# A change to a kernel

A Trainium2 kernel in raw Bass. Each change is traced through the code before it is run; then its result is given, and at the end why.

## The inputs

From the reference program:

~~~python
D_MODEL = 1024
BATCH = 1
SEQ = 256
DEPTH = 1
HEAD_DIM = D_MODEL // 16
N_FOX_HEADS = 8
N_MOBA_HEADS = 8
FOX_WIDTH = N_FOX_HEADS * HEAD_DIM
MOBA_WIDTH = N_MOBA_HEADS * HEAD_DIM
IN_COLS = 3 * FOX_WIDTH + N_FOX_HEADS + 3 * MOBA_WIDTH + 2 * D_MODEL
Q_BLOCK = 128
MOBA_BLOCK = 256
MOBA_TOPK = 3
MOBA_Q_CHUNK = 32
PEER_HEADS = 8
PEER_N_KEYS = 128
PEER_N_EXPERTS = PEER_N_KEYS * PEER_N_KEYS
PEER_TOPK = 16
PEER_QUERY_DIM = 256
PEER_HALF = PEER_QUERY_DIM // 2
PEER_TOKEN_CHUNK = 128
EPS = 1e-6
NEG = -1e30
kernel_name = "hybrid_fox_moba_peer_adaln_block"
_drawn_inputs = setup_inputs
def setup_inputs(seed: int = 0) -> dict:
    key = jax.random.key(seed)
    ks = jax.random.split(key, 20)
    D = D_MODEL
    nrm = lambda k, shape, s: jax.random.normal(k, shape, jnp.float32) * s
    return {
        "x": nrm(ks[0], (BATCH, SEQ, D), 1.0),
        "c": nrm(ks[1], (BATCH, D), 1.0),
        "w_ada": nrm(ks[2], (DEPTH, D, 6 * D), D ** -0.5),
        "b_ada": nrm(ks[3], (DEPTH, 6 * D), 0.02),
        "norm1_g": 1.0 + nrm(ks[4], (DEPTH, D), 0.05),
        "w_in": nrm(ks[5], (DEPTH, D, IN_COLS), D ** -0.5),
        "b_fgate": jnp.linspace(1.0, 4.0, N_FOX_HEADS, dtype=jnp.float32)[None, :] + nrm(ks[6], (DEPTH, N_FOX_HEADS), 0.1),
        "fox_q_g": 1.0 + nrm(ks[7], (DEPTH, HEAD_DIM), 0.05),
        "fox_k_g": 1.0 + nrm(ks[8], (DEPTH, HEAD_DIM), 0.05),
        "moba_q_g": 1.0 + nrm(ks[9], (DEPTH, HEAD_DIM), 0.05),
        "moba_k_g": 1.0 + nrm(ks[10], (DEPTH, HEAD_DIM), 0.05),
        "w_up_fox": nrm(ks[11], (DEPTH, FOX_WIDTH, D), FOX_WIDTH ** -0.5),
        "w_up_moba": nrm(ks[12], (DEPTH, MOBA_WIDTH, D), MOBA_WIDTH ** -0.5),
        "w_out": nrm(ks[13], (DEPTH, D, D), D ** -0.5),
        "norm2_g": 1.0 + nrm(ks[14], (DEPTH, D), 0.05),
        "w_peer_q": nrm(ks[15], (DEPTH, D, PEER_HEADS * PEER_QUERY_DIM), D ** -0.5),
        "peer_sub_keys": nrm(ks[16], (DEPTH, PEER_HEADS, 2, PEER_N_KEYS, PEER_HALF), PEER_HALF ** -0.5),
        "peer_u": nrm(ks[17], (DEPTH, PEER_N_EXPERTS, D), D ** -0.5),
        "peer_v": nrm(ks[18], (DEPTH, PEER_N_EXPERTS, D), (PEER_HEADS * PEER_TOPK) ** -0.5),
    }
def setup_inputs(seed=0):
    import zlib
    import numpy as np
    out = dict(_drawn_inputs(seed))
    spreads = {}
    factors = {'b_ada': 3.555,
     'norm1_g': 3.81,
     'fox_q_g': 8.0,
     'fox_k_g': 8.0,
     'moba_q_g': 8.0,
     'moba_k_g': 8.0,
     'norm2_g': 7.963}
    for name, (base, spread) in spreads.items():
        noise = np.random.default_rng([zlib.crc32(name.encode()), seed]).standard_normal(out[name].shape)
        drawn = base * np.exp(spread * noise) if base else spread * noise
        out[name] = jnp.asarray(drawn.astype(out[name].dtype))
    for name, factor in factors.items():
        out[name] = (out[name] * factor).astype(out[name].dtype)
    return out
~~~

## The kernel

This version passes the check below. Parts that the changes do not touch are left out, as marked.

~~~python
import math
from contextlib import ExitStack
import concourse.bass as bass
from concourse import mybir
F32 = mybir.dt.float32
F32R = mybir.dt.float32r
U32 = mybir.dt.uint32
I32 = mybir.dt.int32
ALU = mybir.AluOpType
ACT = mybir.ActivationFunctionType
AX_X = mybir.AxisListType.X
P = 128
EPS = 1e-6
NEG = -1e30
HD = 64
HEADS = 8
TOPK = 16
LISTS = 2 * HEADS
WIDE = 4
# ... lines 20 to 27 stand in the diff
QA, VA, KA, QB, KB, VB = range(6)
QK = (QA, KA, QB, KB)
NZ_QKV = 6
STEPS = HEADS + 3
NZ = 10
# ... lines 33 to 40 stand in the diff
ROWS = 2 * HEADS * TOPK
GROUPS = [[(0, 1), (1, 1), (2, 2), (4, 2), (6, 2)], [(0, 2), (2, 2), (4, 2), (6, 2)]]
SLOT = {
    "h2T1": 0,
    "queries": ((None, None, 1, 2, 7, 8, 14, 15), (4, 5, 10, 11, 17, 18, 24, 25)),
    "keys": ((None, 0, 4, 10, 18), (30, 38, 46, 54)),
    "pairs": ((None, 1, 6, 12, 20), (32, 40, 48, 56)),
# ... lines 48 to 54 stand in the diff
    for n in range(ROWS):
        while waiting and waiting[0][1] <= n:
            order.insert(0, waiting.pop(0)[0]) if n else order.append(waiting.pop(0)[0])
        name = order.pop(0)
        order.append(name)
        table.append((name, fills.get(name, 0), last.get(name)))
        fills[name] = fills.get(name, 0) + 1
        last[name] = n
# ... lines 63 to 68 left out
    return [m - 1, m] if m % 2 == 1 else []
def z_order(tiles):
    items = []
    behind = []
# ... lines 73 to 86 stand in the diff
    items = [("xT", t, h) for t in range(tiles) for h in range(2)]
    items.append("ada_cols")
    items += [key for key in z_order(tiles) if key[0] != "qkT"]
    for t in range(tiles):
# ... lines 91 to 121 left out
def block_kernel(nc, x, small, b_ada, b_fgate, ada_t, in_t, up_t, out_t, peer_t, keys_t, peer_uv, out):
    T, D = x.shape[1], x.shape[2]
    TILES = T // P
    KD = D // P
    HALF = D // 2
    NG = TILES * HEADS
    GW = HEADS * HD
    slopes = [2.0 ** (-8.0 * (h + 1) / HEADS) for h in range(HEADS)]
# ... lines 130 to 138 stand in the diff
    table = plan_buffers()
    with ExitStack() as ctx:
        def sb(name, shape, dt=F32):
            return ctx.enter_context(nc.sbuf_tensor(name, shape, dt))
        def sem(name):
            return ctx.enter_context(nc.semaphore(name))
        ring = sb("ring", [P, NW, KD, 512])
        qkT = sb("qkT", [P, 4, 4, T])
        v_sb = sb("v_sb", [P, TILES, 2, GW])
        with ExitStack() as first:
            def sb_first(name, shape):
                return first.enter_context(nc.sbuf_tensor(name, shape, F32R))
            hT_hi = sb_first("hT_hi", [P, KD, T])
            hT_lo = sb_first("hT_lo", [P, KD, T])
            w_hi = sb_first("w_hi", [P, NHI, 512])
            w_lo = sb_first("w_lo", [P, NLO, 512])
# ... lines 155 to 164 left out
        score = sb("score", [P, NS, T])
        pT = sb("pT", [P, 2, TILES, P])
        tmp = sb("tmp", [P, 2, 512])
        flat = score[:].rearrange("p a n -> p (a n)")
        qn = flat.rearrange("p (a n) -> p a n", n=512)
# ... lines 170 to 181 left out
        gain = sm[:, 72:76]
        wf = sm[:, 76:140].rearrange("p (k h) -> p k h", h=HEADS)
        group_no = {(t, n): n + t * len(GROUPS[0]) for t in range(TILES) for n in range(len(GROUPS[t]))}
        silu = sb("silu", [P, KD])
# ... lines 186 to 192 stand in the diff
        ones = sb("ones", [P, P])
        mask = sb("mask", [P, T])
        dist = sb("dist", [P, T])
        iota_i = sb("iota_i", [P, TOPK], I32)
        iota_f = sb("iota_f", [P, TOPK])
        ss = sb("ss", [P, TILES * HEADS])
        sq4 = sb("sq4", [P, 4])
        root_of_one = sb("root_of_one", [P, 1])
        nrm = sb("nrm", [P, 4, TILES * HEADS])
        mx = sb("mx", [P, 2, HEADS])
        rsum = sb("rsum", [P, 2, HEADS])
# ... lines 204 to 214 left out
        ps_y = ctx.enter_context(nc.psum_tensor("ps_y", [P, D], F32))
# ... lines 216 to 233 left out
        s_chunk = [sem(f"chunk_landed{n}") for n in range(NW)]
# ... lines 235 to 241 left out
        s_gate = sem("gate_product_ready")
        s_gz = sem("gate_logits_ready")
# ... lines 244 to 247 left out
        s_item = sem("psum_item_ready")
# ... lines 249 to 251 left out
        s_sq = sem("squares_ready")
# ... lines 253 to 257 left out
        s_fone = sem("one_plus_exp_ready")
        s_fln = sem("log_ready")
        s_F = sem("F_ready")
# ... lines 261 to 266 stand in the diff
        s_h_hi = sem("hT_hi_ready")
        s_h_lo = sem("hT_lo_ready")
        s_turned = sem("q_or_k_turned")
        s_turned_read = sem("q_or_k_in_sbuf")
        s_w_hi = sem("weights_hi_ready")
        s_w_lo = sem("weights_lo_ready")
        s_w_used = sem("weight_block_multiplied")
# ... lines 274 to 291 left out
        def bank(key):
            if key in turned_no:
                n = turned_no[key] % 2
                return ps_y[:, n * 512:(n + 1) * 512]
            return banks[plan[key] % NB]
        def await_item(eng, key):
            if key in turned_no:
                eng.wait_ge(s_turned, turned_no[key] + 1)
            else:
                eng.wait_ge(s_item, plan[key] + 1)
        def read(ins, key):
            return ins.then_inc(s_turned_read if key in turned_no else s_bank[plan[key] % NB], 1)
        def await_read(eng, key):
            if key in turned_no:
                eng.wait_ge(s_turned_read, turned_no[key] + 1)
            else:
                eng.wait_ge(s_bank[plan[key] % NB], plan[key] // NB + 1)
        def await_chunk_read(eng, n):
            what, m = chunks[n]
            if what == "ada" and m < ADA_FIRST:
                if m < ADA_FIRST - 1:
                    eng.wait_ge(s_summed, m + 1)
                else:
# ... lines 315 to 335 stand in the diff
                await_item(eng, {"0": ("o", 1, 1), "1": ("qp", 1, 5), "2": ("qp", 1, 3), "3": ("up", 1, 1, 1)}[name[1]])
        def gates_done(u):
            return [n // KD * TILES + t for n in gate_blocks(u) if n % KD == KD - 1 for t in range(TILES)]
        block = ctx.enter_context(nc.Block())
        @block.sync
        def _(sp):
            def chunk(n):
                what, m = chunks[n]
                if n >= NW:
                    await_chunk_read(sp, n - NW)
                dst = ring[:, n % NW, :, :]
                src = {"ada": ada_t, "z": in_t, "up": up_t, "out": out_t}[what][m]
                sp.dma_start(dst, src).then_inc(s_chunk[n % NW], 16)
            sp.dma_start(sm[:], small).then_inc(s_small, 16)
            chunk(0)
            sp.dma_start(x_sb[:], x[0].rearrange("(t p) d -> p t d", p=P)).then_inc(s_x, 16)
            for n in range(1, ADA_FIRST):
                chunk(n)
            sp.wait_ge(s_zero, 1)
            for r, at in enumerate((2, 4, 3, 5)):
# ... lines 356 to 362 stand in the diff
            await_item(sp, ("up", 1, 1, 0))
            sp.dma_start(peer_place[1], peer_t[1]).then_inc(s_peer[1], 16)
            await_item(sp, ("o", 1, 3))
            sp.dma_start(peer_place[2], peer_t[2]).then_inc(s_peer[2], 16)
            await_item(sp, ("qp", 1, 1))
            sp.dma_start(peer_place[3], peer_t[3]).then_inc(s_peer[3], 16)
            for t in range(TILES):
                for h in range(2):
                    cut = slice(h * HALF, (h + 1) * HALF)
                    sp.wait_ge(s_yrow, 2 * t + h + 1)
                    sp.dma_start(out[0, t * P:(t + 1) * P, cut], wide[:, cut]).then_inc(s_stored, 16)
            sp.wait_ge(s_stored, 32 * TILES)
        @block.gpsimd
        def _(pool):
# ... lines 377 to 379 left out
            pool.affine_select(out=ident[:], in_=ident[:], compare_op=ALU.not_equal, fill=1.0, base=0,
                               pattern=[[-1, P]], channel_multiplier=1).then_inc(s_const, 1)
            pool.memset(rows[:], 0.0).then_inc(s_zero, 1)
            pool.memset(mask[:], 0.0).then_inc(s_pool, 1)
            pool.memset(sel[:], 0.0).then_inc(s_pool, 1)
# ... lines 385 to 391 stand in the diff
            pool.tensor_copy(dist[:], dist_i).then_inc(s_pool, 1)
            pool.tensor_copy(iota_f[:], iota_i[:]).then_inc(s_const, 1)
            pool.wait_ge(s_pool, 7)
            pool.affine_select(out=dist[:], in_=dist[:], compare_op=ALU.is_ge, fill=-NEG, base=P,
                               pattern=[[-1, T]], channel_multiplier=1).then_inc(s_const, 1)
# ... lines 397 to 408 left out
        def _(dve):
            steps = [0]
            def link(ins):
                steps[0] += 1
                ins.then_inc(s_dve, 1)
                dve.wait_ge(s_dve, steps[0])
            roots = [0]
            def inverse_root(n, count):
                v, r, q, m = (nrm[:, j, 0:count] for j in range(4))
                roots[0] += 1
                dve.tensor_scalar(v, ss[:, 0:count], 1.0 / n, EPS, ALU.mult, ALU.add).then_inc(s_var, 1)
                dve.wait_ge(s_root, roots[0])
                link(dve.reciprocal(r, q))
                link(dve.tensor_tensor(m, r, r, ALU.mult))
                link(dve.tensor_tensor(m, m, v, ALU.mult))
                link(dve.tensor_scalar(m, m, -0.5, 1.5, ALU.mult, ALU.add))
                link(dve.tensor_tensor(v, r, m, ALU.mult))
            def partials(first, last):
                for j in range(first, last):
                    n, k = j // KD, j % KD
                    acc = sums[:, n % 2, :]
                    no = chunk_no["ada", n]
                    w = ring[:, no % NW, k, :]
                    if k == 0:
                        dve.wait_ge(s_chunk[no % NW], 16 * (no // NW + 1))
                        if n >= ADA_FIRST + 2:
                            await_item(dve, ("ada", n - 2))
                        r, h = (n - ADA_FIRST) // 2, n % 2
                        bias = rows[:, (0, 2, 1, 3)[r], h * HALF:(h + 1) * HALF]
                        link(dve.scalar_tensor_tensor(out=acc, in0=w, scalar=silu[:, 0:1], in1=bias,
                                                      op0=ALU.mult, op1=ALU.add))
                        continue
                    ins = dve.scalar_tensor_tensor(out=acc, in0=w, scalar=silu[:, k:k + 1], in1=acc,
                                                   op0=ALU.mult, op1=ALU.add)
                    if k < KD - 1:
                        link(ins)
# ... lines 445 to 456 stand in the diff
                acc = sums_first[:, n % 2, :]
                dve.wait_ge(s_chunk[n % NW], 16)
# ... lines 459 to 465 stand in the diff
                ins.then_inc(s_acc, 1)
            dve.wait_ge(s_small, 16)
            dve.wait_ge(s_sig, 1)
# ... lines 469 to 475 stand in the diff
                inverse_root(D, 1)
                if t:
                    await_item(dve, ("xT", t - 1, 1))
                dve.tensor_scalar(wide[:], x_sb[:, t, :], nrm[:, 0, 0:1], None, ALU.mult).then_inc(s_xn, 1)
                dve.wait_ge(s_xn, t + 1)
            for n in range(1, ADA_FIRST):
                partials_first(n)
            await_item(dve, "ada_cols")
# ... lines 484 to 486 left out
            await_read(dve, "ada_cols")
            dve.scalar_tensor_tensor(out=a1[:], in0=mod[:, 8:16], scalar=1.0, in1=cols[:, 8:16],
                                     op0=ALU.add, op1=ALU.mult).then_inc(s_a1, 1)
            dve.wait_ge(s_a1, 1)
            for k in range(KD):
# ... lines 492 to 494 left out
                if k % 4 == 3:
                    read(ins, key)
                else:
                    ins.then_inc(s_h, 1)
            def h_low():
                for n in range(KD // 2):
                    cut = slice(2 * n, 2 * n + 2)
# ... lines 502 to 508 stand in the diff
                read(dve.tensor_scalar(xs, bank("f")[0:HEADS, 0:T], bf[:, 0:1], None, ALU.add), "f")
                await_read(dve, "f")
# ... lines 511 to 561 stand in the diff
                par = g
                for s in range(STEPS):
                    if s < HEADS:
                        key = ("S", t, g, s)
                        sl = score[:, s % NS, 0:nk]
                        await_item(dve, key)
                        if n0 + s >= NS:
                            o = n0 + s - NS
# ... lines 570 to 590 stand in the diff
                    await_read(dve, ("ada", n))
                for h in range(2):
                    key = ("g2", h)
                    await_item(dve, key)
                    cut = slice(h * HALF, (h + 1) * HALF)
                    read(dve.scalar_tensor_tensor(out=rows[:, 1, cut], in0=rows[:, 1, cut], scalar=1.0,
                                                  in1=bank(key)[:], op0=ALU.add, op1=ALU.mult), key)
                    await_read(dve, key)
            def up(t, c_):
                for g in range(2):
                    key = ("up", t, c_, g)
                    await_item(dve, key)
                    dve.wait_ge(s_sigmoid, 4 * t + 2 * c_ + g + 1)
                    read(dve.tensor_tensor(tmp[:, g, :], gates[:, t, 2 * g + c_, :], bank(key)[:], ALU.mult), key)
                    await_read(dve, key)
                if t:
                    await_item(dve, ("mixT", t - 1, c_))
                dve.tensor_tensor(wide[:, c_ * 512:(c_ + 1) * 512], tmp[:, 0, :], tmp[:, 1, :],
                                  ALU.add).then_inc(s_xn, 1)
                dve.wait_ge(s_xn, TILES + t * 2 + c_ + 1)
            def out_part(t, q):
                key = ("o", t, q)
                cut = slice(q * 256, (q + 1) * 256)
                await_item(dve, key)
                read(dve.tensor_tensor(tmp[:, q % 2, 0:256], bank(key)[:, 0:256], rows[:, 0, cut], ALU.mult), key)
                await_read(dve, key)
# ... lines 617 to 664 left out
            def choose_experts(t, n):
                h, nh = GROUPS[t][n]
                nk = nh * TOPK
                tp = tv[:, 0:nh, :]
                at = t * P + h * TOPK
# ... lines 670 to 672 left out
                lo, hi, l2, h2_ = (pw[:, n, 0:nk] for n in range(4))
# ... lines 674 to 703 left out
            behind = {}
# ... lines 705 to 712 left out
            def dots(pair):
                for n in (2 * pair, 2 * pair + 1):
                    dve.wait_ge(s_uv[table[n][0]], 16 * (table[n][1] + 1))
                    at = n % (2 * TOPK)
# ... lines 717 to 754 left out
        def _(act):
            rooted = [0]
            def root(count):
                rooted[0] += 1
                act.wait_ge(s_var, rooted[0])
                act.activation(nrm[:, 2, 0:count], nrm[:, 0, 0:count], ACT.Sqrt).then_inc(s_root, 1)
            act.dma_start(bf[:], b_fgate.rearrange("a h -> h a")).then_inc(s_bf, 16)
            act.wait_ge(s_small, 16)
            act.activation(silu[:], cols[:, 0:KD], ACT.Sigmoid).then_inc(s_sig, 1)
            act.wait_ge(s_x, 16)
            for t in range(TILES):
                act.activation(tmp[:].rearrange("p a n -> p (a n)"), x_sb[:, t, :], ACT.Square,
                               accum_out=ss[:, 0:1]).then_inc(s_sq, 1)
# ... lines 768 to 777 left out
            def h_high():
                await_read(act, ("xT", 0, 1))
                await_read(act, ("xT", 1, 1))
                for n in range(KD // 2):
# ... lines 782 to 798 stand in the diff
            qk = 0
            behind = []
            def qk_out():
                c_, t = behind.pop(0)
                key = ("qkT", c_, t)
                await_item(act, key)
                place = QK.index(c_)
                ins = act.activation(qkT[:, place, :, t * P:(t + 1) * P],
                                     bank(key)[:].rearrange("p (a n) -> p a n", n=P), ACT.Copy,
                                     scale=gain[:, place:place + 1])
                read(ins, key)
            def row_out(n):
                key = ("ada", n)
                await_item(act, key)
# ... lines 813 to 820 stand in the diff
                    if c_ in QK:
                        if qk >= 2:
# ... lines 823 to 846 stand in the diff
                    act.wait_ge(s_gate, m + 1)
                    act.activation(gates[:, m % TILES, m // TILES, :], ps_y[:, (m % 2) * 512:(m % 2 + 1) * 512],
                                   ACT.Copy).then_inc(s_gz, 1)
            def sigmoids(t):
                act.wait_ge(s_gz, 4 * TILES)
# ... lines 852 to 855 left out
            def norm2_diagonals():
                for k in range(KD):
                    act.activation(diag[:, k, :], ident[:], ACT.Copy, scale=cols[:, 16 + k:17 + k]).then_inc(s_dg, 1)
            def attention(t, g):
                nk = (t + 1) * P
                n0 = (t * 2 + g) * HEADS
                for s in range(STEPS):
# ... lines 863 to 870 stand in the diff
                        await_item(act, key)
                        read(act.activation(pT[:, h % 2, 0:t + 1, :],
                                            bank(key)[:, 0:nk].rearrange("p (a n) -> p a n", n=P), ACT.Copy), key)
                    if 0 <= s - 3 < HEADS and (s - 3) % 2 == 1:
                        pair = (s - 3) // 2
                        key = ("y", t, g, pair)
                        await_item(act, key)
                        read(act.activation(yT[:, t, g, pair, :], bank(key)[:, 0:P], ACT.Copy), key)
                    between((2 * t + g) * STEPS + s)
            def to_tT(t, name, h):
                key = (name, t, h)
                await_item(act, key)
# ... lines 883 to 887 left out
            def queries(t, m):
                key = ("qp", t, m)
                await_item(act, key)
                read(act.activation(qp[:, m % 2, :, :],
                                    bank(key)[:, 0:2 * P].rearrange("p (a n) -> p a n", n=P), ACT.Copy), key)
                if scored(t, m):
                    key = ("sc", t, m)
                    first, width = scored(t, m)[0], 2 * P * len(scored(t, m))
                    await_item(act, key)
# ... lines 897 to 905 left out
            def expert_weights(pair):
                first = 2 * pair
                at, two = first % (2 * TOPK), slice(first % TOPK, first % TOPK + 2)
# ... lines 909 to 911 left out
                for n in (first, first + 1):
                    c_ = n % TOPK
                    act.activation(ew[:, c_:c_ + 1], g_sb[:, n:n + 1], ACT.Copy,
                                   scale=gel[:, c_:c_ + 1]).then_inc(s_ew, 1)
                for n in (first, first + 1):
# ... lines 917 to 920 left out
                    act.activation(diag[:, n % ND, :], ident[:], ACT.Copy,
                                   scale=ew[:, c_:c_ + 1]).then_inc(s_diag, 1)
            behind = {}
# ... lines 924 to 956 left out
        def _(pe):
            def fill(key):
                n = plan[key]
                if n >= NB:
                    pe.wait_ge(s_bank[n % NB], n // NB)
                return banks[n % NB]
            def done(ins):
                return ins.then_inc(s_item, 1)
            def chunk(key):
                n = chunk_no[key]
                pe.wait_ge(s_chunk[n % NW], 16 * (n // NW + 1))
# ... lines 968 to 973 left out
            def ada_row(n):
                pe.wait_ge(s_acc, n + 1)
                done(pe.matmul(fill(("ada", n))[:], ones[:], sums[:, n % 2, :], start=True, stop=True))
            def ada_first(n):
                b = bank("ada_cols")
# ... lines 979 to 987 stand in the diff
                                    ones[:, 0:1], start=True, stop=True)
                if n < ADA_FIRST - 1:
                    ins.then_inc(s_summed, 1)
# ... lines 991 to 999 left out
            for n in range(1, ADA_FIRST):
                ada_first(n)
            def h_ready(t, k):
                if k % 4 == 3:
# ... lines 1004 to 1009 stand in the diff
                    for k in range(KD):
                        ins = pe.matmul(b[0:HEADS, 0:T], wf[:, k, :], hT[:, k, :], start=(k == 0), stop=(k == KD - 1))
                    done(ins)
                elif key == "Fcol":
                    pe.wait_ge(s_F, 1)
                    b = fill(key)
                    for t in range(TILES):
                        ins = pe.transpose(b[:, t * HEADS:(t + 1) * HEADS], fx[:, 1, t * P:(t + 1) * P],
                                           ident[0:HEADS, 0:HEADS])
                    done(ins)
                elif key[0] == "ada":
                    ada_row(key[1])
                elif key[0] == "z":
# ... lines 1023 to 1034 stand in the diff
                                done(ins)
                else:
                    await_read(pe, ("z",) + key[1:])
                    n = turned_no[key]
                    if n >= 2:
                        pe.wait_ge(s_turned_read, n - 1)
# ... lines 1041 to 1065 stand in the diff
                for j in gate_blocks(u):
                    gate_block(j)
            def norm2_rows():
                for h in range(2):
                    pe.wait_ge(s_dg, 4 * h + 4)
                    b = fill(("g2", h))
# ... lines 1072 to 1075 left out
            def attention(t, g):
                nk = (t + 1) * P
                n0 = (t * 2 + g) * HEADS
                if t == 0:
                    for u in range(TILES):
                        await_read(pe, ("qkT", (QA, QB)[g], u))
                        await_read(pe, ("qkT", (KA, KB)[g], u))
                        await_read(pe, ("z", (VA, VB)[g], u))
                for s in range(STEPS):
                    if s < HEADS:
                        b = fill(("S", t, g, s))
                        at = HD * (s % 2)
                        q = qkT[at:at + HD, 2 * g, s // 2, t * P:(t + 1) * P]
# ... lines 1089 to 1095 stand in the diff
                        b = fill(("PT", t, g, h))
                        pe.wait_ge(s_prob, n0 + h + 1)
                        for m in range(t + 1):
                            ins = pe.transpose(b[:, m * P:(m + 1) * P], score[:, h % NS, m * P:(m + 1) * P], ident[:])
                        done(ins)
                    if 0 <= s - 3 < HEADS:
# ... lines 1102 to 1104 left out
                        await_read(pe, ("PT", t, g, h))
                        at = HD * (h % 2)
# ... lines 1107 to 1115 left out
            def up(t, c_, g):
                await_read(pe, ("y", t, 0, 3))
                await_read(pe, ("y", t, 1, 3))
# ... lines 1119 to 1137 left out
            def queries(t, m):
# ... lines 1139 to 1141 left out
                for j in range(2):
                    at = m % 2 * 256 + j * P
# ... lines 1144 to 1159 left out
            behind = {}
# ... lines 1161 to 1165 left out
            def add_rows(pair):
                for n in (2 * pair, 2 * pair + 1):
                    first, last = n % P == 0, n % P == P - 1
# ... lines 1169 to 1203 left out
def kernel(**inputs):
# ... lines 1205 to 1216 left out
    at = [0, 1024, 512] + [f_at + 8 + n * 512 for n in range(7)]
# ... lines 1218 to 1234 left out
    for name in _INS:
        v = np.ascontiguousarray(data[name])
        arrays[f"in_{name}"] = v
        args.append(nc.dram_tensor(f"in_{name}", v.shape, mybir.dt.from_np(v.dtype), kind="ExternalInput").ap())
# ... lines 1239 to 1242 left out
~~~

## The check

Each version is built for the chip and then run in the instruction-level simulator with its race detector on. The run must end, and the outputs must be finite and agree with the reference within bounds. A version can fail by a data race, a semaphore race, a deadlock, NaN or inf, wrong values, a read of memory that it has not written, or a refusal by the build. The simulator fills memory that was never written with NaN and refuses most reads of bytes that still belong to an earlier tile. The race detector takes semaphore waits and drains, with what follows from them, as order. Queue order serves between TensorE's matmuls and transposes, except in the row-tile case below; on another engine it does not order a compute instruction's write after an earlier compute instruction's read, whatever the distance. It also counts as data races, when nothing orders them, two engines on one PSUM bank and 32-partition quadrant, reads included; two matmuls from different row tiles of one tiling mode into one bank and quadrant; and two Pool instructions in which different Q7 cores both read or both write the same 16 partitions, the cores being counted from each operand's start partition. A wait on an engine's compute instruction covers its earlier compute instructions. Most reads of SBUF or PSUM bytes last written under another tensor's name are refused, padding included.

## Change 1, to the kernel above

~~~diff
--- before.py
+++ after.py
@@ -20,8 +20,8 @@
 NARROW = 4
 NCAND = WIDE * TOPK + (TOPK - WIDE) * NARROW
 NW = 4
-NHI = 6
-NLO = 4
+NHI = 5
+NLO = 5
 ND = 8
 NB = 6
 NS = 4
@@ -33,8 +33,11 @@
 NGATE = NZ - NZ_QKV
 ADA = 12
 ADA_FIRST = 4
-ADA_SPLIT = 6
-ADA_LATE = {8: 10, 16: 11}
+ADA_SPLIT = (6, 6, 6, 7)
+FAST = (VA, KA, QB, KB) + tuple(range(NZ_QKV, NZ))
+FAST_QKV = 4
+ADA_DURING = {QA: 4, KA: 5, VB: 6}
+ADA_LATE = {8: 7, 16: 8, 24: 9, 32: 10, 40: 11}
 ADA_LATE_FIRST = min(ADA_LATE.values())
 ALL_STEPS = 4 * STEPS
 PAIRS = TOPK // 2
@@ -48,7 +51,7 @@
     "experts": ((None, 2, 8, 14, 22), (34, 42, 50, 58)),
 }
 BUFFERS = [("V", 0), ("E", 0), ("R3a", 0), ("R3b", 0), ("R0a", 0), ("R0b", 0),
-           ("R2a", 26), ("R2b", 27), ("R1a", 40), ("R1b", 41), ("Ka", 54), ("Kb", 55)]
+           ("R2a", 32), ("R2b", 33), ("R1a", 46), ("R1b", 47), ("Ka", 62), ("Kb", 63)]
 def plan_buffers():
     order, waiting = [], list(BUFFERS)
     fills, last, table = {}, {}, []
@@ -73,14 +76,14 @@
     for c in range(NZ_QKV):
         items += [("z", c, t) for t in range(tiles)]
         items += behind
-        if c == VA:
+        if c == QA:
             items.append("f")
+        if c == KB:
+            items.append("Fcol")
         behind = [("qkT", c, t) for t in range(tiles)] if c in QK else []
-        if c == KA:
-            items.append("Fcol")
-        if c:
-            items.append(("ada", ADA_FIRST + c - 1))
-    return items + behind + [("ada", ADA_FIRST + NZ_QKV - 1)]
+        if c in ADA_DURING and c != VB:
+            behind.append(("ada", ADA_DURING[c]))
+    return items + behind + [("ada", ADA_DURING[VB])]
 def query_items(t, m):
     return [("qp", t, m)] + [("sc", t, m)] * (len(scored(t, m)) > 0)
 def psum_plan(tiles):
@@ -130,9 +133,8 @@
     plan = psum_plan(TILES)
     assert TILES == 2 and KD == 8 and GW == 512 and NG * TOPK == ROWS
     chunks = [("ada", n) for n in range(ADA_FIRST)]
-    for n in range(ADA - ADA_FIRST):
-        chunks += [("z", n), ("ada", ADA_FIRST + n)]
-    chunks += [("z", n) for n in range(ADA - ADA_FIRST, NZ)]
+    chunks += [("z", QA), ("z", VA), ("ada", 4), ("z", KA), ("ada", 5), ("z", QB), ("ada", 6), ("z", KB), ("z", VB)]
+    chunks += [("z", 6), ("ada", 7), ("ada", 8), ("z", 7), ("ada", 9), ("z", 8), ("ada", 10), ("z", 9), ("ada", 11)]
     chunks += [("up", 0), ("up", 1), ("out", 0), ("out", 1)]
     chunk_no = {key: n for n, key in enumerate(chunks)}
     assert [chunk_no[key] % NW for key in (("up", 0), ("up", 1), ("out", 0), ("out", 1))] == [2, 3, 0, 1]
@@ -186,7 +188,7 @@
         mod = sb("mod", [P, 16])
         a1 = sb("a1", [P, KD])
         bf = sb("bf", [HEADS, 1])
-        fx = sb("fx", [HEADS, 4, T])
+        fx = sb("fx", [HEADS, 3, T])
         sel = sb("sel", [HEADS, HEADS, P])
         fcol = sb("fcol", [P, TILES, HEADS])
         ident = sb("ident", [P, P])
@@ -261,6 +263,7 @@
         s_dg = sem("column_diagonal_ready")
         s_sc_max = sem("score_max_ready")
         s_exp = sem("exp_ready")
+        s_recip = sem("inverse_of_sum_ready")
         s_prob = sem("prob_ready")
         s_h = sem("hT_blocks_ready")
         s_h1 = sem("second_tile_hT_blocks_ready")
@@ -315,21 +318,23 @@
                     await_item(eng, "ada_cols")
             elif what == "ada":
                 eng.wait_ge(s_acc, m + 1)
-            elif m < NZ_QKV:
+            elif m in FAST:
+                eng.wait_ge(s_w_lo, (FAST.index(m) + 1) * KD)
+            else:
                 await_item(eng, ("z", m, TILES - 1))
-            else:
-                eng.wait_ge(s_w_lo, (m - NZ_QKV + 1) * KD)
         def await_block(eng, j):
             n, k = j // KD, j % KD
             if k < KD - 1:
                 eng.wait_ge(s_w_used, n * (KD - 1) + k + 1)
+            elif n < FAST_QKV:
+                await_item(eng, ("z", FAST[n], TILES - 1))
             else:
-                eng.wait_ge(s_gate, (n + 1) * TILES)
+                eng.wait_ge(s_gate, (n - FAST_QKV + 1) * TILES)
         def await_first_use(eng, name):
             if name == "V":
                 await_item(eng, ("y", 1, 1, 3))
             elif name == "E":
-                await_block(eng, NGATE * KD - 1)
+                await_block(eng, len(FAST) * KD - 1)
             elif name[0] == "K":
                 await_item(eng, ("qp", 1, 7))
             else:
@@ -356,7 +361,7 @@
                 sp.dma_start(rows[0:1, r, :], b_ada[0:1, at * D:(at + 1) * D]).then_inc(s_bias, 16)
             for n in range(ADA_FIRST, len(chunks)):
                 chunk(n)
-            await_block(sp, NGATE * KD - 1)
+            await_block(sp, len(FAST) * KD - 1)
             sp.dma_start(skT[:], keys_t).then_inc(s_keys, 16)
             await_item(sp, ("S", 1, 1, HEADS - 1))
             sp.dma_start(peer_place[0], peer_t[0]).then_inc(s_peer[0], 16)
@@ -385,7 +390,7 @@
             pool.iota(dist_i, pattern=[[-1, T]], base=P, channel_multiplier=1).then_inc(s_pool, 1)
             pool.iota(iota_i[:], pattern=[[1, TOPK]], base=0, channel_multiplier=0).then_inc(s_pool, 1)
             pool.wait_ge(s_pool, 6)
-            pool.affine_select(out=mask[:], in_=mask[:], compare_op=ALU.is_ge, fill=NEG, base=P,
+            pool.affine_select(out=mask[:], in_=mask[:], compare_op=ALU.is_ge, fill=-NEG, base=P,
                                pattern=[[-1, T]], channel_multiplier=1).then_inc(s_const, 1)
             pool.affine_select(out=sel[:], in_=sel[:], compare_op=ALU.not_equal, fill=1.0, base=0,
                                pattern=[[-1, HEADS], [0, P]], channel_multiplier=1).then_inc(s_const, 1)
@@ -445,12 +450,12 @@
                     else:
                         ins.then_inc(s_acc, 1)
             def low_parts(first, last):
-                for j in range(first, min(last, NGATE * KD)):
+                for j in range(first, min(last, len(FAST) * KD)):
                     n, k = j // KD, j % KD
                     dve.wait_ge(s_w_hi, j + 1)
                     if j >= NLO:
                         await_block(dve, j - NLO)
-                    w = ring[:, chunk_no["z", NZ_QKV + n] % NW, k, :]
+                    w = ring[:, chunk_no["z", FAST[n]] % NW, k, :]
                     dve.tensor_tensor(w_lo[:, j % NLO, :], w, w_hi[:, j % NHI, :].bitcast(F32),
                                       ALU.subtract).then_inc(s_w_lo, 1)
             def partials_first(n):
@@ -459,7 +464,7 @@
                 if n >= 2:
                     dve.wait_ge(s_summed, n - 1)
                 ins = dve.tensor_scalar(acc, ring[:, n, 0, :], silu[:, 0:1], None, ALU.mult)
-                for k in range(1, ADA_SPLIT):
+                for k in range(1, ADA_SPLIT[n]):
                     link(ins)
                     ins = dve.scalar_tensor_tensor(out=acc, in0=ring[:, n, k, :], scalar=silu[:, k:k + 1],
                                                    in1=acc, op0=ALU.mult, op1=ALU.add)
@@ -469,7 +474,7 @@
             dve.tensor_tensor(silu[:], silu[:], cols[:, 0:KD], ALU.mult).then_inc(s_silu, 1)
             dve.wait_ge(s_silu, 1)
             for n in (0, 2):
-                link(dve.tensor_scalar(gain[:, n:n + 1], gain[:, n:n + 1], HD ** -0.5, None, ALU.mult))
+                link(dve.tensor_scalar(gain[:, n:n + 1], gain[:, n:n + 1], -HD ** -0.5, None, ALU.mult))
             partials_first(0)
             for t in range(TILES):
                 dve.wait_ge(s_sq, t + 1)
@@ -502,7 +507,7 @@
                     dve.wait_ge(s_h_hi, n + 1)
                     dve.tensor_tensor(hT_lo[:, cut, :], hT[:, cut, :], hT_hi[:, cut, :].bitcast(F32),
                                       ALU.subtract).then_inc(s_h_lo, 1)
-            xs, a, b, neg = (fx[:, n, :] for n in range(4))
+            xs, a, b = (fx[:, n, :] for n in range(3))
             def forget_logits():
                 dve.wait_ge(s_bf, 16)
                 await_item(dve, "f")
@@ -511,51 +516,66 @@
                 link(dve.scalar_tensor_tensor(out=a, in0=xs, scalar=-1.0, in1=xs, op0=ALU.mult, op1=ALU.min))
                 dve.tensor_scalar(xs, xs, 0.0, None, ALU.min).then_inc(s_fneg, 1)
                 dve.wait_ge(s_fneg, 1)
-            def forget_gates():
+            def forget_plus_one():
                 dve.wait_ge(s_fexp, 1)
                 dve.tensor_scalar(b, b, 1.0, None, ALU.add).then_inc(s_fone, 1)
+            def forget_sums():
                 dve.wait_ge(s_fln, 1)
                 link(dve.tensor_tensor(xs, xs, a, ALU.subtract))
                 link(dve.memset(b, 1.0))
-                link(dve.tensor_tensor_scan(a, b, xs, 0.0, ALU.mult, ALU.add))
-                dve.tensor_scalar(neg, a, -1.0, None, ALU.mult).then_inc(s_F, 1)
+                dve.tensor_tensor_scan(a, b, xs, 0.0, ALU.mult, ALU.add).then_inc(s_F, 1)
+            z_seen = [0]
+            def norm_piece(c_, piece):
+                first = QK.index(c_) * TILES
+                if piece < TILES:
+                    t = piece
+                    dve.wait_ge(s_sq, TILES + first + t + 1)
+                    link(dve.tensor_reduce(ss[:, t * HEADS:(t + 1) * HEADS],
+                                           tmp[:, t, :].rearrange("p (h d) -> p h d", d=HD), AX_X, ALU.add))
+                elif piece == TILES:
+                    inverse_root(HD, TILES * HEADS)
+                elif piece <= 2 * TILES:
+                    t = piece - TILES - 1
+                    key = ("z", c_, t)
+                    if z_seen[0] >= 2:
+                        pc, pt = [(a, b) for a in QK for b in range(TILES)][z_seen[0] - 2]
+                        await_item(dve, ("qkT", pc, pt))
+                    ins = dve.tensor_tensor(
+                        qn[:, z_seen[0] % 2, :].rearrange("p (h d) -> p h d", d=HD),
+                        bank(key)[:].rearrange("p (h d) -> p h d", d=HD),
+                        nrm[:, 0, t * HEADS:(t + 1) * HEADS].unsqueeze(2).to_broadcast([P, HEADS, HD]), ALU.mult)
+                    read(ins, key)
+                    z_seen[0] += 1
             dve.wait_ge(s_bias, 4 * 16)
-            norms = 0
             for c_ in range(NZ_QKV):
-                partials((ADA_FIRST + c_) * KD, (ADA_FIRST + c_ + 1) * KD)
-                if c_ == VA:
+                if c_ == QA:
                     h_low()
+                    low_parts(0, NLO)
+                if c_ == KA:
                     forget_logits()
-                if c_ == QB:
+                for k in range(KD):
+                    if c_ in FAST:
+                        j = FAST.index(c_) * KD + NLO + k
+                        low_parts(j, j + 1)
+                    if c_ - 1 in QK:
+                        norm_piece(c_ - 1, k)
+                    if c_ in ADA_DURING:
+                        j = ADA_DURING[c_] * KD + k
+                        partials(j, j + 1)
+                    if c_ == KA and k == 4:
+                        forget_plus_one()
+                if c_ == KA:
+                    forget_sums()
+                if c_ == VB:
                     await_item(dve, "Fcol")
                     read(dve.tensor_copy(fcol[:].rearrange("p t h -> p (t h)"),
                                          bank("Fcol")[:, 0:TILES * HEADS]), "Fcol")
-                if c_ not in QK:
-                    continue
-                for t in range(TILES):
-                    dve.wait_ge(s_sq, TILES + norms + t + 1)
-                    link(dve.tensor_reduce(ss[:, t * HEADS:(t + 1) * HEADS],
-                                           tmp[:, t, :].rearrange("p (h d) -> p h d", d=HD), AX_X, ALU.add))
-                inverse_root(HD, TILES * HEADS)
-                for t in range(TILES):
-                    key = ("z", c_, t)
-                    if norms >= 2:
-                        pc, pt = [(a, b) for a in QK for b in range(TILES)][norms - 2]
-                        await_item(dve, ("qkT", pc, pt))
-                    ins = dve.tensor_tensor(
-                        qn[:, norms % 2, :].rearrange("p (h d) -> p h d", d=HD),
-                        bank(key)[:].rearrange("p (h d) -> p h d", d=HD),
-                        nrm[:, 0, t * HEADS:(t + 1) * HEADS].unsqueeze(2).to_broadcast([P, HEADS, HD]), ALU.mult)
-                    read(ins, key)
-                    norms += 1
-                if c_ == KA:
-                    forget_gates()
-            low_parts(0, NLO)
             def between(u):
                 first = ADA_LATE_FIRST * KD + u
                 partials(first, min(first + 1, ADA * KD))
                 for n in (gate_blocks(u - 1) if u else ()):
-                    low_parts(NLO + n, NLO + n + 1)
+                    j = FAST_QKV * KD + NLO + n
+                    low_parts(j, j + 1)
             def attention(t, g):
                 nk = (t + 1) * P
                 n0 = (t * 2 + g) * HEADS
@@ -570,21 +590,17 @@
                             await_item(dve, ("PT", o // (2 * HEADS), o // HEADS % 2, o % HEADS))
                         if g == 0:
                             ins = dve.scalar_tensor_tensor(out=sl, in0=bank(key)[:, 0:nk], scalar=fcol[:, t, s:s + 1],
-                                                           in1=mask[:, T - nk:T], op0=ALU.add, op1=ALU.add)
+                                                           in1=mask[:, T - nk:T], op0=ALU.subtract, op1=ALU.add)
                         else:
-                            ins = dve.scalar_tensor_tensor(out=sl, in0=dist[:, T - nk:T], scalar=-slopes[s],
+                            ins = dve.scalar_tensor_tensor(out=sl, in0=dist[:, T - nk:T], scalar=slopes[s],
                                                            in1=bank(key)[:, 0:nk], op0=ALU.mult, op1=ALU.add)
                         read(ins, key)
                         await_read(dve, key)
-                        link(dve.tensor_reduce(mx[:, par, s:s + 1], sl, AX_X, ALU.max))
-                        dve.tensor_scalar(mx[:, par, s:s + 1], mx[:, par, s:s + 1], -1.0, None,
-                                          ALU.mult).then_inc(s_sc_max, 1)
+                        dve.tensor_reduce(mx[:, par, s:s + 1], sl, AX_X, ALU.min).then_inc(s_sc_max, 1)
                     if 1 <= s <= HEADS:
                         o = s - 1
                         dve.wait_ge(s_exp, n0 + o + 1)
-                        link(dve.reciprocal(rsum[:, par, o:o + 1], rsum[:, par, o:o + 1]))
-                        po = score[:, o % NS, 0:nk]
-                        dve.tensor_scalar(po, po, rsum[:, par, o:o + 1], None, ALU.mult).then_inc(s_prob, 1)
+                        dve.reciprocal(rsum[:, par, o:o + 1], rsum[:, par, o:o + 1]).then_inc(s_recip, 1)
                     between((2 * t + g) * STEPS + s)
             def norm2_scale():
                 for n in (8, 9):
@@ -782,17 +798,18 @@
                     cut = slice(2 * n, 2 * n + 2)
                     act.activation(hT_hi[:, cut, :], hT[:, cut, :], ACT.Copy).then_inc(s_h_hi, 1)
             def round_weights(first, last):
-                for j in range(first, min(last, NGATE * KD)):
+                for j in range(first, min(last, len(FAST) * KD)):
                     n, k = j // KD, j % KD
-                    no = chunk_no["z", NZ_QKV + n]
+                    no = chunk_no["z", FAST[n]]
                     if k == 0:
                         act.wait_ge(s_chunk[no % NW], 16 * (no // NW + 1))
                     if j >= NHI:
                         await_block(act, j - NHI)
                     act.activation(w_hi[:, j % NHI, :], ring[:, no % NW, k, :], ACT.Copy).then_inc(s_w_hi, 1)
-            def forget_logs():
+            def forget_exp():
                 act.wait_ge(s_fneg, 1)
                 act.activation(fx[:, 2, :], fx[:, 1, :], ACT.Exp).then_inc(s_fexp, 1)
+            def forget_log():
                 act.wait_ge(s_fone, 1)
                 act.activation(fx[:, 1, :], fx[:, 2, :], ACT.Ln).then_inc(s_fln, 1)
             qk_items = [("z", a, b) for a in QK for b in range(TILES)]
@@ -813,8 +830,19 @@
                 r, h = (0, 2, 1, 3)[(n - ADA_FIRST) // 2], n % 2
                 read(act.activation(rows[:, r, h * HALF:(h + 1) * HALF], bank(key)[:], ACT.Copy), key)
             for c_ in range(NZ_QKV):
-                if c_ == VA:
+                if c_ == QA:
                     h_high()
+                    round_weights(0, NHI)
+                for k in range(KD):
+                    if c_ in FAST:
+                        j = FAST.index(c_) * KD + NHI + k
+                        round_weights(j, j + 1)
+                    if c_ == KA and k == 3:
+                        forget_exp()
+                    if c_ == KA and k == 6:
+                        forget_log()
+                    if c_ - 1 in QK and k == TILES:
+                        root(TILES * HEADS)
                 for t in range(TILES):
                     key = ("z", c_, t)
                     await_item(act, key)
@@ -823,24 +851,20 @@
                             await_read(act, qk_items[qk - 2])
                         act.activation(tmp[:, qk % 2, :], bank(key)[:], ACT.Square).then_inc(s_sq, 1)
                         qk += 1
-                        if t == TILES - 1:
-                            root(TILES * HEADS)
                         behind.append((c_, t))
                     else:
                         read(act.activation(v_sb[:, t, 0 if c_ == VA else 1, :], bank(key)[:], ACT.Copy), key)
                 while behind and behind[0][0] < c_:
                     qk_out()
-                if c_ == KA:
-                    forget_logs()
-                if c_:
-                    row_out(ADA_FIRST + c_ - 1)
+                if c_ - 1 in ADA_DURING:
+                    row_out(ADA_DURING[c_ - 1])
             while behind:
                 qk_out()
-            row_out(ADA_FIRST + NZ_QKV - 1)
-            round_weights(0, NHI)
+            row_out(ADA_DURING[VB])
             def between(u):
                 for n in (gate_blocks(u - 1) if u else ()):
-                    round_weights(NHI + n, NHI + n + 1)
+                    j = FAST_QKV * KD + NHI + n
+                    round_weights(j, j + 1)
                 if u in ADA_LATE:
                     row_out(ADA_LATE[u])
                 for m in gates_done(u):
@@ -863,8 +887,13 @@
                     if s < HEADS:
                         act.wait_ge(s_sc_max, n0 + s + 1)
                         sl = score[:, s % NS, 0:nk]
-                        act.activation(sl, sl, ACT.Exp, bias=mx[:, g, s:s + 1],
+                        act.activation(sl, sl, ACT.Exp, bias=mx[:, g, s:s + 1], scale=-1.0,
                                        accum_out=rsum[:, g, s:s + 1]).then_inc(s_exp, 1)
+                    if 1 <= s <= HEADS:
+                        o = s - 1
+                        act.wait_ge(s_recip, n0 + o + 1)
+                        po = score[:, o % NS, 0:nk]
+                        act.activation(po, po, ACT.Copy, scale=rsum[:, g, o:o + 1]).then_inc(s_prob, 1)
                     if 0 <= s - 2 < HEADS:
                         h = s - 2
                         key = ("PT", t, g, h)
@@ -979,9 +1008,10 @@
                 w = ring[:, n, :, :]
                 pe.wait_ge(s_chunk[n], 16)
                 for m in range(4):
-                    for k in range(ADA_SPLIT, KD):
+                    for k in range(ADA_SPLIT[n], KD):
                         pe.matmul(b[:, 4 * (ADA_FIRST + n) + m:4 * (ADA_FIRST + n) + m + 1],
-                                  w[:, k, m * P:(m + 1) * P], silu[:, k:k + 1], start=(k == ADA_SPLIT), stop=(k == KD - 1))
+                                  w[:, k, m * P:(m + 1) * P], silu[:, k:k + 1],
+                                  start=(k == ADA_SPLIT[n]), stop=(k == KD - 1))
                 pe.wait_ge(s_acc, n + 1)
                 for m in range(4):
                     ins = pe.matmul(b[:, 4 * n + m:4 * n + m + 1], sums_first[:, n % 2, m * P:(m + 1) * P],
@@ -1004,6 +1034,21 @@
                     await_read(pe, ("xT", t, k // 4))
                 else:
                     pe.wait_ge((s_h, s_h1)[t], k // 4 * 3 + k % 4 + 1)
+            def fast_block(j, spots, ready):
+                k = j % KD
+                if j < KD:
+                    pe.wait_ge(s_h_lo, k // 2 + 1)
+                hi, lo = w_hi[:, j % NHI, :], w_lo[:, j % NLO, :]
+                pe.wait_ge(s_w_lo, j + 1)
+                for t, spot in enumerate(spots):
+                    at = slice(t * P, (t + 1) * P)
+                    pe.matmul(spot, hT_hi[:, k, at], hi, start=(k == 0), stop=False)
+                    pe.matmul(spot, hT_lo[:, k, at], hi, start=False, stop=False)
+                    ins = pe.matmul(spot, hT_hi[:, k, at], lo, start=False, stop=(k == KD - 1))
+                    if k == KD - 1:
+                        ins.then_inc(ready, 1)
+                if k < KD - 1:
+                    ins.then_inc(s_w_used, 1)
             for key in z_order(TILES):
                 if key == "f":
                     b = fill(key)
@@ -1023,12 +1068,15 @@
                     c_, t = key[1:]
                     if t:
                         continue
+                    spots = [fill(("z", c_, t))[:] for t in range(TILES)]
+                    if c_ in FAST:
+                        for k in range(KD):
+                            fast_block(FAST.index(c_) * KD + k, spots, s_item)
+                        continue
                     w = chunk(("z", c_))
-                    spots = [fill(("z", c_, t))[:] for t in range(TILES)]
                     for k in range(KD):
                         for t in range(TILES):
-                            if c_ == QA:
-                                h_ready(t, k)
+                            h_ready(t, k)
                             ins = pe.matmul(spots[t], hT[:, k, t * P:(t + 1) * P], w[:, k, :],
                                             start=(k == 0), stop=(k == KD - 1))
                             if k == KD - 1:
@@ -1041,25 +1089,13 @@
                     for j in range(4):
                         ins = pe.transpose(bank(key)[:, j * P:(j + 1) * P], qn[:, n % 2, j * P:(j + 1) * P], ident[:])
                     ins.then_inc(s_turned, 1)
-            def gate_block(j):
-                n, k = j // KD, j % KD
-                if j == 0:
+            def gate_block(n):
+                j = FAST_QKV * KD + n
+                if n == 0:
                     pe.wait_ge(s_turned_read, len(turned_no))
-                    pe.wait_ge(s_h_lo, KD // 2)
-                elif k == 0:
-                    pe.wait_ge(s_gz, n * TILES)
-                hi, lo = w_hi[:, j % NHI, :], w_lo[:, j % NLO, :]
-                pe.wait_ge(s_w_lo, j + 1)
-                for t in range(TILES):
-                    at = slice(t * P, (t + 1) * P)
-                    spot = ps_y[:, t * 512:(t + 1) * 512]
-                    pe.matmul(spot, hT_hi[:, k, at], hi, start=(k == 0), stop=False)
-                    pe.matmul(spot, hT_lo[:, k, at], hi, start=False, stop=False)
-                    ins = pe.matmul(spot, hT_hi[:, k, at], lo, start=False, stop=(k == KD - 1))
-                    if k == KD - 1:
-                        ins.then_inc(s_gate, 1)
-                if k < KD - 1:
-                    ins.then_inc(s_w_used, 1)
+                elif n % KD == 0:
+                    pe.wait_ge(s_gz, n // KD * TILES)
+                fast_block(j, [ps_y[:, t * 512:(t + 1) * 512] for t in range(TILES)], s_gate)
             def between(u):
                 if u in ADA_LATE:
                     ada_row(ADA_LATE[u])
@@ -1089,7 +1125,7 @@
                         k = qkT[at:at + HD, 2 * g + 1, s // 2, 0:nk]
                         ins = pe.matmul(b[:, 0:nk], q, k, start=True, stop=(g == 1))
                         if g == 0:
-                            ins = pe.matmul(b[:, 0:nk], sel[:, s, :], fx[:, 3, 0:nk], start=False, stop=True)
+                            ins = pe.matmul(b[:, 0:nk], sel[:, s, :], fx[:, 1, 0:nk], start=False, stop=True)
                         done(ins)
                     if 0 <= s - 2 < HEADS:
                         h = s - 2
~~~

### Trace

1. The diff, hunk by hunk.
 - NHI 6 to 5 and NLO 4 to 5. ADA_SPLIT becomes a tuple. FAST, FAST_QKV, ADA_DURING and a longer ADA_LATE are new.
 - BUFFERS start numbers move.
 - `z_order`: "f" goes behind QA, "Fcol" behind KB, and ada rows 4, 5, 6 take new places.
 - `chunks`: new order of ring fills.
 - `fx` shrinks to 3 rows. Semaphore `s_recip` is new.
 - `await_chunk_read`, `await_block` and the E and skT waits are rekeyed to FAST.
 - `mask` fill, q gains, `fcol` op, slopes, max/min and exp scale change sign.
 - DVE z loop: rewritten into pieces of k, with `low_parts`, `norm_piece`, `partials` and forget steps interleaved, and the `fcol` copy moved to the end of VB.
 - DVE attention: one reduce per head and no probability multiply. Act now multiplies by `rsum`.
 - Act z loop: rounding interleaved, root at k == 2.
 - PE: `ada_first` split per n, `fast_block` shared by z and gates, forget row read from `fx[:, 1]`.

2. Ring order. Chunks 0-3 are ada 0-3, then QA 4, VA 5, ada4 6, KA 7, ada5 8, QB 9, ada6 10, KB 11, VB 12, z6 13, ada7 14, ada8 15, z7 16, ada9 17, z8 18, ada10 19, z9 20, ada11 21, up 22 and 23, out 24 and 25. The residues 2, 3, 0, 1 satisfy the assert. Chunk 9 waits for chunk 5 through `s_w_lo` 8, chunk 13 for chunk 9 through 24, chunk 16 for chunk 12 through item z VB. `low_parts` waits for `s_w_hi`, so `s_w_lo` also covers Act's ring read. Slot reuse is ordered.

3. Do the rounded slots recycle properly? Act fills block 5 after `await_block(0)`, that is `s_w_used` 1. DVE fills its `w_lo` slot after the same. Block 12 waits for block 7, whose last k gives item z VA tile 1. Block 37 waits for block 32, `s_w_used` 29 = 4*7+1. DVE has reached block 36 when KB ends (24+5+7), and `between` resumes at 37+n. No block is skipped or doubled.

4. Can the interleaving deadlock? In VA at k = 2 Act rounds block 7, then runs `root`; DVE does low 7, then `inverse_root`. The orders agree. In KA Act does `forget_exp` at k = 3 and the log at 6; DVE adds one at k = 4 and awaits the log after k = 7. PE runs zVA, qkT QA, ada4, zKA, zQB, qkT KA, ada5, zKB, qkT QB, Fcol, zVB, qkT KB, ada6, and Act drains in that order. Items after ada_cols (4) number QA 5, 6, f 7, VA 8, 9, ada4 10, KA 11, 12, QB 13, 14, ada5 15, KB 16, 17, Fcol 18, VB 19, 20, ada6 21; each bank's former reader precedes its refill (17 needs 11, normalised in QB at k = 3). Late rows: ada 7 closes at u = 7, and PE takes it at 8; ada 11 closes at u = 39, taken at 40. The body of `gate_blocks` is left out, so the pacing of chunk 17 against the partials of u = 16 stays open.

5. Signs. q gains are negative, so PSUM holds minus qk plus F of the key; `fcol` is subtracted; masked places get +1e30. The row minimum is minus the maximum, and Exp uses scale -1 with that bias. For g = 1 slope times dist is added, with dist filled at +1e30. These agree. ADA_SPLIT[3] = 7 leaves DVE k = 0..6 and PE k = 7 with start and stop together.

6. Act's in-place product. Exp for head o, `s_exp`, DVE reciprocal, `s_recip`, Act Copy: the wait orders the exp write before the Copy read. Rewriting slot o%4 goes through `s_prob`, PE, item PT and DVE's wait. `rsum` and `mx` for t = 1 are ordered by the same chain. Closed.

7. Is `nrm` rewritten while the normalise still reads it? The reduces in pieces 0 and 1 wait for `s_sq`, which Act raises after `await_read(act, qk_items[qk - 2])`, so both earlier normalises are complete. Closed.

8. The moved `fcol` copy. Formerly it ran in QB, and the reduces after it went through `link`, whose wait covers earlier DVE instructions. Now it is the last work of c_ == VB: "read(dve.tensor_copy(fcol[:]..., bank("Fcol")...), "Fcol")". It raises s_bank[18 % 6 = 0] to 4, and no `await_read(dve, "Fcol")` follows. The loop ends there; the trailing `low_parts(0, NLO)` has gone.

9. Does anything order that copy before the first use? Head (0, 0, 0) does `await_item(dve, ("S", 0, 0, 0))`, then `scalar_tensor_tensor` with `scalar=fcol[:, t, s:s + 1]`. With n0 + s = 0 the PT wait does not run. Could S itself imply the copy? PE reaches S after ada6, which needs `s_acc` 7, raised by the partial at k = 7, before the copy. For g = 0 PE awaits qkT QA, KA and z VA reads. If S is item 22, its bank is 4, last held by KB tile 0, also read before the copy. Bank 0, whose count would cover the copy, is not met until item 24. The plan lines after ada6 are left out, but no printed wait for S(0, 0, 0) names s_bank[0] at 4.

10. Does DVE queue order suffice? The Trainium skill's VectorE page says the drain does not make a same-engine read-after-write safe, and measures a [P, 1] statistic used as the next instruction's scalar operand as stale. That is this pattern: `fcol` written, then read as a pointer scalar, with only a wait on PE's item in between. The kernel places `link` or `await_read` after its other such writes. The lines calling `attention` are left out; a DVE wait that covers the copy, or an explicit drain, would be needed there to close it, and none is printed.

11. Forecast. Ring order, slot recycling, bank order and signs hold as far as printed. The removed reduces carried the wait that followed the `fcol` copy, and its first scalar read now has no order behind it. A data race on `fcol` at the first attention head is the likely first failure. What remains in doubt is an unprinted wait before the call, and the pacing of `gate_blocks`.

Verdict before the run: it fails with a data race (chance of passing: 22 in 100).

### Result

The version failed with a data race.

~~~text
RaceCondition: Single-core race (core 0)
READ(fcol) without proper synchronization with prior op WRITE(fcol) which is DVE instruction #166, but this READ is only synchronized with DVE instructions through #165.
Prior Instruction I-1567 : DVE TensorCopy wait:S[psum_item_ready]>=19 out=[dt.float32@fcol_set:[[16, 128], [1, 16]]] in=[dt.float32@bank0_set:[[512, 128], [1, 16]]]  update:S[bank_read0]++1
Current Instruction I-1569 : DVE TensorScalarPtr wait:S[psum_item_ready]>=23 out=[dt.float32@score_set:[[1024, 128], [1, 128]]] in=[dt.float32@bank4_set:[[512, 128], [1, 128]], dt.float32@fcol_set:[[16, 128], [1, 1]], dt.float32@mask_set+128:[[256, 128], [1, 128]]] op0=AluOpType.subtract reverse0=False op1=AluOpType.add reverse1=False apply_transpose=False is_tensor_scalar_addr=False is_scalar_tensor_tensor=True is_tensor_tensor_scan=False negate_second_output=False  update:S[bank_read4]++1
~~~

## Trying a fix

Steps 8 to 10 found this fault. Write #166 is I-1567, the copy that raises bank_read0; the unordered reader is I-1569, waiting for psum_item_ready 23. Its ordering stops at #165. A repair can supply the wait on the copy's own count, directly after it, as its sibling PSUM readers have.

~~~diff
--- before.py
+++ after.py
@@ -571,4 +571,5 @@
                     read(dve.tensor_copy(fcol[:].rearrange("p t h -> p (t h)"),
                                          bank("Fcol")[:, 0:TILES * HEADS]), "Fcol")
+                    await_read(dve, "Fcol")
             def between(u):
                 first = ADA_LATE_FIRST * KD + u
~~~

Fcol is item 18, so the new wait asks for bank_read0 to reach 4, which the copy itself supplies; earlier readers of bank 0 are already done. Every later read of fcol then follows the write, and no new cycle or memory use arises. The remaining risk is a fault past the first head: pacing in the left-out gate_blocks, the moved buffer starts, or rounding in the split projections. A pass is more likely than not. Chance of passing: 82 in 100.

The patched version passed the check.

The run confirms that the one wait removes the race and that no race, deadlock or wrong value lay behind it; the patched version was not run on a chip. It cures the fault and gives up only DVE running on past a small copy. The same wait just before the first attention head would also do. One phrase is too wide: "as its sibling PSUM readers have". In `norm_piece`, `read(ins, key)` has no `await_read` after it.

## Why change 1 failed

The deciding rule is the check's: on DVE, queue order does not make a write visible to a later read, so a wait that covers the write, or a drain, has to stand between them. Before change 1 the copy ran in the QB pass, and the `link(dve.tensor_reduce(...))` waits after it covered it.

On a chip. The Trainium skill's VectorE page measures its stale case on two consecutive instructions with no semaphore between them; here the read first waits for PE's item, so harm on a chip is unclear (not run).

The trace in hindsight. Steps 8 to 10 decided it, and they hold in what carries the forecast.

Two sentences are inexact. Step 10 says that `link` or `await_read` follows the other such writes; `silu`, also read as a pointer scalar, is followed by a wait on `s_silu`. Step 11 speaks of removed reduces; they stay, in `norm_piece`, and it is the copy that moved behind the last of them.

Step 9 rested on plan lines left out after ada6, and the message bears out its supposition that S is item 22. Step 10 rested on unseen lines before the `attention` call; the result shows that no wait on the copy stood there. Step 4 left the `gate_blocks` pacing open; the patched version has the same code there and passed, so the simulator at least finds no deadlock in it.

To carry over. When a write is moved, check which later waits had covered it in its old place, and whether a wait or drain that covers it still stands before the first read, a pointer-scalar read included.
